# A change to a kernel

A Trainium2 kernel in Tile. Each change is traced through the code before it is run; then its result is given, and at the end why.

## The inputs

From the reference program:

~~~python
D_MODEL = 1024
BATCH = 1
SEQ = 128
DEPTH = 2
DEC_BATCH = 1
DEC_SEQ = 1024
PAST_LEN = 128
GRID_W = 64
HEAD_DIM = 64
N_ATT_HEADS = 4
ATT_WIDTH = N_ATT_HEADS * 2 * HEAD_DIM
N_FOURIER_GROUPS = 4
FOURIER_GROUP_DIM = 64
FOURIER_WIDTH = N_FOURIER_GROUPS * FOURIER_GROUP_DIM
N_GMLP_HEADS = 4
GMLP_HEAD_DIM = 64
GMLP_WIDTH = N_GMLP_HEADS * GMLP_HEAD_DIM
CHUNK = 128
MIX_WIDTH = ATT_WIDTH + FOURIER_WIDTH + GMLP_WIDTH
IN_WIDTH = 4 * ATT_WIDTH + 2 * FOURIER_WIDTH + 3 * GMLP_WIDTH
ROPE_THETA = 10000.0
DEEPNORM_ALPHA = (2.0 * DEPTH) ** 0.25
DEEPNORM_BETA = (8.0 * DEPTH) ** -0.25
LN_EPS = 1e-5
RMS_EPS = 1e-5
BLOCK_Q = 128
kernel_name = 'hybrid_diffattn_fnet_gmlp_flow_step'
_drawn_inputs = setup_inputs
def setup_inputs(seed: int = 0) -> dict:
    key = jax.random.key(seed)
    ks = jax.random.split(key, 20)
    f32 = jnp.float32
    def nrm(k, shape, s):
        return jax.random.normal(k, shape, f32) * s
    return {
        'x_prompt': nrm(ks[0], (BATCH, SEQ, D_MODEL), 1.0),
        'x_sample': nrm(ks[1], (DEC_BATCH, DEC_SEQ, D_MODEL), 1.0),
        'c': nrm(ks[2], (DEC_BATCH, D_MODEL), 1.0),
        'cache_k': nrm(ks[3], (DEC_BATCH, DEPTH, N_ATT_HEADS, PAST_LEN, 2 * HEAD_DIM), 1.0),
        'cache_v': nrm(ks[4], (DEC_BATCH, DEPTH, N_ATT_HEADS, PAST_LEN, 2 * HEAD_DIM), 1.0),
        'c_ctx': nrm(ks[5], (D_MODEL,), 1.0),
        'w_ada': nrm(ks[6], (DEPTH, D_MODEL, 3 * D_MODEL), D_MODEL ** -0.5),
        'b_ada': nrm(ks[7], (DEPTH, 3 * D_MODEL), 0.02),
        'w_in': nrm(ks[8], (DEPTH, D_MODEL, IN_WIDTH), D_MODEL ** -0.5),
        'w_out': nrm(ks[9], (DEPTH, MIX_WIDTH, D_MODEL), DEEPNORM_BETA * MIX_WIDTH ** -0.5),
        'lam_q1': nrm(ks[10], (DEPTH, HEAD_DIM), 0.1),
        'lam_k1': nrm(ks[11], (DEPTH, HEAD_DIM), 0.1),
        'lam_q2': nrm(ks[12], (DEPTH, HEAD_DIM), 0.1),
        'lam_k2': nrm(ks[13], (DEPTH, HEAD_DIM), 0.1),
        'subln_w': 1.0 + nrm(ks[14], (DEPTH, 2 * HEAD_DIM), 0.02),
        'fourier_w': nrm(ks[15], (DEPTH, N_FOURIER_GROUPS, FOURIER_GROUP_DIM, FOURIER_GROUP_DIM), FOURIER_GROUP_DIM ** -0.5),
        'gmlp_ws': nrm(ks[16], (DEPTH, N_GMLP_HEADS, CHUNK, CHUNK), CHUNK ** -0.5),
        'gmlp_bs': nrm(ks[17], (DEPTH, N_GMLP_HEADS, CHUNK), 0.02),
        'ln_g': 1.0 + nrm(ks[18], (DEPTH, D_MODEL), 0.02),
        'ln_b': nrm(ks[19], (DEPTH, D_MODEL), 0.02),
    }
def setup_inputs(seed=0):
    import zlib
    import numpy as np
    out = dict(_drawn_inputs(seed))
    spreads = {}
    factors = {'cache_k': 6.319,
     'cache_v': 5.984,
     'lam_q1': 8.0,
     'lam_k1': 8.0,
     'lam_q2': 5.034,
     'lam_k2': 4.164,
     'subln_w': 8.0,
     'gmlp_bs': 8.0}
    for name, (base, spread) in spreads.items():
        noise = np.random.default_rng([zlib.crc32(name.encode()), seed]).standard_normal(out[name].shape)
        drawn = base * np.exp(spread * noise) if base else spread * noise
        out[name] = __import__('jax').numpy.asarray(drawn.astype(out[name].dtype))
    for name, factor in factors.items():
        out[name] = (out[name] * factor).astype(out[name].dtype)
    return out
~~~

## The kernel

This version passes the check below. Parts that the changes do not touch are left out, as marked.

~~~python
import math
from contextlib import ExitStack
import numpy as np
import concourse.bass as bass
import concourse.tile as tile
from concourse import mybir
from concourse._compat import with_exitstack
F32 = mybir.dt.float32
F32R = mybir.dt.float32r
AF = mybir.ActivationFunctionType
ALU = mybir.AluOpType
AX = mybir.AxisListType
D = 1024
L = 2
H = 4
SEQ_S = 1024
SEQ_P = 128
NT = 9
TOK = 1152
CH = 384
KT = 8
ALPHA = (2.0 * L) ** 0.25
LN_EPS = 1e-5
RMS_EPS = 1e-5
LAM_INIT = [0.8 - 0.6 * math.exp(-0.3 * l) for l in range(L)]
SWAP = [k ^ 16 for k in range(32)]
PACE = 2
SHARE = [1, 1, 1, 1]
EARLY, LATE = 200, 0
MODS_POOL = (1, 5)
MHEAD = 2
MFILL = 500
START_X = (1, 2, 0, 1, 1, 1, 1, 2)
START_W = (0, 0, 1, 2, 0, 0, 0, 0)
H_POOL = ()
AFF = 3
NACT = ()
NEARLY = 6
SPLIT = ()
FILL = [1500, 1500, 1700, 3000]
U_Q, U_K, U_V, U_G, U_F, U_GF, U_U, U_VM, U_GM = 0, 4, 8, 12, 16, 18, 20, 22, 24
X_TAGS = {"wr": ("wraw", "woraw", "wada", "tabr", "mr", "ba"), "z": ("zz", "sh", "gt", "vT", "gmt", "gmg", "fot", "vs", "bd", "pqp", "ws", "kc", "vc", "Pp", "modacc"), "Q": ("Q", "bdr", "wsr", "h32"),
          "sq": ("sq", "wft", "dftp", "msq", "bds", "cb", "cs4")}
X_BUFS = {"wr": 2, "z": 3, "Q": 2, "sq": 3, "X": 2}
X_TAGS = {n: t for t, names in X_TAGS.items() for n in names}
def f(ap):
    return ap.bitcast(F32)
@with_exitstack
def backbone_step(ctx, tc, xs, xp, cT, w_ada, b_ada, w_in, w_out, ckT, cv, lamv, wf, wsT, bsT,
                  ln_g, ln_b, cst, rope, dft, y_s, y_p, new_k, new_v):
    nc = tc.nc
    pe, dve, act, pool, sp = nc.tensor, nc.vector, nc.scalar, nc.gpsimd, nc.sync
    cp = ctx.enter_context(tc.tile_pool(name="cp", bufs=1))
    hp = ctx.enter_context(tc.tile_pool(name="hp", bufs=1))
    wp = ctx.enter_context(tc.tile_pool(name="wp", bufs=3))
    bp = ctx.enter_context(tc.tile_pool(name="bp", bufs=1))
    st = ctx.enter_context(tc.tile_pool(name="st", bufs=4))
    ps = ctx.enter_context(tc.tile_pool(name="ps", bufs=1, space=bass.MemoryType.PSUM))
    dr = ctx.enter_context(tc.tile_pool(name="dr", bufs=1, space=bass.MemoryType.DRAM))
    def psS(shape=(128, 3, 512), name="S"):
        return ps.tile(list(shape), F32, name=name, tag="S", bufs=2)
    def psM(shape=(128, 512), name="mm"):
        return ps.tile(list(shape), F32, name=name, tag="mm", bufs=2)
    def tW(shape, name="w", dt=F32R):
        return wp.tile(list(shape), dt, name=name, tag="W", bufs=3)
    def tX(shape, name="x", dt=F32):
        tag = X_TAGS.get(name, "X")
        return wp.tile(list(shape), dt, name=name, tag=tag, bufs=X_BUFS[tag])
    def tB(tag, shape, name, dt=F32R):
        return bp.tile(list(shape), dt, name=name, tag=tag, bufs=2)
    def tR(shape=(128, TOK), name="r", dt=F32):
        return bp.tile(list(shape), dt, name=name, tag="R", bufs=3)
    def tP(shape=(128, TOK), name="p", dt=F32):
        return bp.tile(list(shape), dt, name=name, tag="P", bufs=3)
    def tA(shape=(128, 2, NT, 256), name="a", dt=F32R):
        return bp.tile(list(shape), dt, name=name, tag="A", bufs=1)
    def small(shape, name, bufs=3, dt=F32):
        return st.tile(list(shape), dt, name=name, tag=name, bufs=bufs)
    cs = cp.tile([128, 256], F32, name="cs")
    sp.dma_start(cs, cst[:, 0:256])
    ident, onesm = cs[:, 0:128], cs[:, 128:256]
    rp = cp.tile([128, 2, SEQ_S], F32, name="rp")
    epsr = cp.tile([128, 1], F32, name="epsr")
    halfn = cp.tile([128, 1], F32, name="halfn")
    dve.memset(epsr, RMS_EPS)
    dve.memset(halfn, -0.5)
    sel2 = cp.tile([128, 2, 2], F32, name="sel2")
    dve.memset(sel2, 0.0)
    for c in range(2):
        dve.memset(sel2[:, c, c:c + 1], 1.0)
    csil = cp.tile([128, KT, 2], F32, name="csil")
    cs4 = tX([128, KT, 4], "cs4", F32R)
    cb = tX([128, 34], "cb")
    modT = [cp.tile([128, 2, KT, 2], F32, name=f"modT{l}") for l in range(L)]
    gate_d = dr.tile([L, 2, D], F32, name="gate_d")
    x1_d = [dr.tile([128, D], F32, name=f"x1_{t}") for t in range(NT)]
    mix_d = [dr.tile([128, NT, 6, 128], F32, name=f"mix_{l}") for l in range(L)]
    neglam = cp.tile([128, L], F32, name="neglam")
    subs = cp.tile([128, L], F32, name="subs")
    def silu_c():
        sp.dma_start(cb, cT)
        c_in = cb[:, 0:16]
        e = tX([128, KT * 2], "gt")
        t = act.activation(e, c_in, AF.Tanh, scale=0.5)
        with tc.issue_after(t.ins):
            act.preload_act_table_set("natural_log_exp_and_others")
        dve.tensor_scalar(e, e, 0.5, 0.5, op0=ALU.mult, op1=ALU.add)
        c2 = csil.rearrange("p k c -> p (k c)")
        dve.tensor_tensor(c2, c_in, e, op=ALU.mult)
        dve.tensor_copy(cs4[:, :, 0:2], csil)
        dve.tensor_tensor(cs4[:, :, 2:4], csil, f(cs4[:, :, 0:2]), op=ALU.subtract)
    def small_consts():
        lt = tB("K", [128, 512], "lamt", F32)
        sp.dma_start(lt, lamv.partition_broadcast(128))
        pr = tB("V", [128, 256], "lamp", F32)
        dve.tensor_tensor(pr, lt[:, 0:256], lt[:, 256:512], op=ALU.mult)
        s = tX([128, 4], "gt")
        dve.tensor_reduce(s, pr.rearrange("p (a d) -> p a d", a=4), axis=AX.X, op=ALU.add)
        act.activation(s, s, AF.Exp)
        for l in range(L):
            dve.scalar_tensor_tensor(neglam[:, l:l + 1], s[:, L + l:L + l + 1], -LAM_INIT[l], s[:, l:l + 1],
                                     op0=ALU.add, op1=ALU.subtract)
            dve.tensor_scalar(subs[:, l:l + 1], cb[:, 32 + l:33 + l], -0.5 * (1.0 - LAM_INIT[l]), None, op0=ALU.mult)
    def mods_bias(l, part):
        ba = tX([2, D], "ba")
        sp.dma_start(ba, b_ada[l, part * D:(part + 1) * D].partition_broadcast(2))
        return ba
    def mods_finish(l, part, acc, ba):
        for n in range(2):
            dve.tensor_tensor(ba[:, n * 512:(n + 1) * 512], acc[n], ba[:, n * 512:(n + 1) * 512], op=ALU.add)
        if part == 2:
            sp.dma_start(gate_d[l], ba)
            return
        pt = psM((128, KT, 2), "modt")
        for kt in range(KT):
            pe.transpose(pt[:, kt, :], ba[:, kt * 128:(kt + 1) * 128], ident[0:2, 0:2])
        if part == 1:
            dve.tensor_scalar(modT[l][:, 1], pt, 1.0, None, op0=ALU.add)
        else:
            dve.tensor_copy(modT[l][:, 0], pt)
    def mods(l, part):
        acc = [tX([128, D], "macc") for _ in range(2)]
        for kt in range(KT):
# ... lines 144 to 157 left out
        for n in range(2):
            for c in range(2):
                pe.matmul(mres[:, n], lhsT=sel2[:, c], rhs=acc[c][:, n * 512:(n + 1) * 512], start=c == 0, stop=c == 1)
        mods_finish(l, part, [mres[:, n] for n in range(2)], ba)
        yield 1000
    def norm_stats(src):
        bs = small([128, 2, 6], "bns")
        for i in range(2):
            dve.bn_stats(bs[:, i], src[:, i * 512:(i + 1) * 512])
        mv = small([128, 2], "mv")
        dve.bn_aggr(mv, bs)
        rs = small([128, 2], "rs")
        dve.tensor_scalar(rs[:, 0:1], mv[:, 1:2], LN_EPS, None, op0=ALU.add)
        pool.tensor_tensor(rs[:, 1:2], rs[:, 0:1], halfn, op=ALU.pow)
        return mv[:, 0:1], rs[:, 1:2]
    def normalize(dst, src, on_act=False):
        mu, rstd = norm_stats(src)
        if on_act:
            nb = small([128, 1], "nb")
            dve.scalar_tensor_tensor(nb, mu, -1.0, rstd, op0=ALU.mult, op1=ALU.mult)
            act.activation(dst, src, AF.Identity, bias=nb, scale=rstd)
        else:
            dve.tensor_scalar(dst, src, mu, rstd, op0=ALU.subtract, op1=ALU.mult)
    def load_x0(t):
        if t in (5, 6, 8):
            xn = tX((128, D), "x0") if t == 5 else tB("K" if t == 6 else "V", (128, D), "x0", F32)
        else:
            xn = (tR if t % 2 else tP)((128, D), "x0")
        sp.dma_start(xn, xp if t == 8 else xs[t * 128:(t + 1) * 128])
        return xn
    Hc = {}
    def new_h():
        for c in range(3):
            Hc[c] = hp.tile([128, 2, KT, CH], F32R, name=f"H{c}", tag=f"H{c}", bufs=1)
    def make_h(l, t, xn):
        cnd = 1 if t == 8 else 0
        c, o = t // 3, (t % 3) * 128
        for half in range(2):
            ks = slice(half * 4, half * 4 + 4)
            h32 = tX([128, 4, 128], "h32")
            pt = psS((128, 4, 128), "xt")
            for j in range(4):
                kt = half * 4 + j
                pe.transpose(pt[:, j, :], xn[:, kt * 128:(kt + 1) * 128], ident)
            for j in range(4):
                kt = half * 4 + j
                sc, sh = modT[l][:, 1, kt, cnd:cnd + 1], modT[l][:, 0, kt, cnd:cnd + 1]
                if half == 0 or l:
                    act.activation(h32[:, j], pt[:, j], AF.Identity, bias=sh, scale=sc)
                else:
                    dve.tensor_scalar(h32[:, j], pt[:, j], sc, sh, op0=ALU.mult, op1=ALU.add)
            hi, lo = Hc[c][:, 0, ks, o:o + 128], Hc[c][:, 1, ks, o:o + 128]
            act.activation(hi, h32, AF.Copy)
            pool.tensor_tensor(lo, h32, f(hi), op=ALU.subtract)
    def make_h_pair(l, c, kp, xs3):
        h32 = tX([128, 2, CH], "h32")
        if c == 1 and kp % 2 == 0:
            pts = [psM((128, CH), "xt") for _ in range(2)]
        else:
            pt = psS((128, 2, 512), "xt")
            pts = [pt[:, 0, :CH], pt[:, 1, :CH]]
        for j in range(2):
            kt = 2 * kp + j
            pt = pts[j]
            for i, xn in enumerate(xs3):
                pe.transpose(pt[:, i * 128:(i + 1) * 128], xn[:, kt * 128:(kt + 1) * 128], ident)
            for cnd, sl in ((0, slice(0, 256 if c == 2 else CH)), (1, slice(256, CH))):
                if cnd == 0 or c == 2:
                    sc, sh = modT[l][:, 1, kt, cnd:cnd + 1], modT[l][:, 0, kt, cnd:cnd + 1]
                    if j and c >= AFF:
                        dve.tensor_scalar(h32[:, j, sl], pt[:, sl], sc, sh, op0=ALU.mult, op1=ALU.add)
                    else:
                        act.activation(h32[:, j, sl], pt[:, sl], AF.Identity, bias=sh, scale=sc)
        ks = slice(2 * kp, 2 * kp + 2)
        hi, lo = Hc[c][:, 0, ks], Hc[c][:, 1, ks]
        act.activation(hi, h32, AF.Copy)
        (pool if c * 4 + kp in H_POOL else dve).tensor_tensor(lo, h32, f(hi), op=ALU.subtract)
    def start(proj):
        raw = [hp.tile([128, 3, KT, 256], F32, name="wa", tag=f"H{c}", bufs=1) for c in (1, 2)]
        raw.append(tA((128, 2, KT, 256), "wa", F32))
        raw = [r[:, i] for r in raw for i in range(r.shape[1])]
        xn = []
        Hc[0] = hp.tile([128, 2, KT, CH], F32R, name="H0", tag="H0", bufs=1)
        z = psS(name="z")
        def project(q):
            for kt in (2 * q, 2 * q + 1):
                for i in range(3):
                    for n, (a, b) in enumerate(((0, 0), (0, 1), (1, 0))):
                        pe.matmul(z[:, i, :CH], lhsT=proj.w[i][:, a, kt, :], rhs=Hc[0][:, b, kt, :],
                                  start=kt == 0 and n == 0, stop=kt == KT - 1 and n == 2)
        for q in range(4):
            cols = slice(q * 256, q * 256 + 256)
            for part in (1, 0):
# ... lines 251 to 258 left out
                        normalize(xn[-1], xn[-1], on_act=len(xn) in NACT)
                for _ in range(START_W[b]):
                    proj.load_to(proj.loaded, "wraw2" if proj.loaded else "wraw")
                n = 4 if b in SPLIT else 2
                acc = psM((n, 256), "macc")
                if b in SPLIT:
                    for hf in range(2):
                        hl = tB("KV"[hf], (128, 2, 4, 256), "was")
                        split(hl[:, 0], hl[:, 1], w[:, 4 * hf:4 * hf + 4], dve)
                        for e, m in ((0, 4), (1, 2)):
                            for k in range(4):
                                kt = 4 * hf + k
                                pe.matmul(acc[0:m], lhsT=cs4[:, kt, 0:m], rhs=hl[:, e, k],
                                          start=kt == e == 0, stop=e == 1 and kt == KT - 1)
                else:
                    for kt in range(KT):
                        pe.matmul(acc, lhsT=csil[:, kt, :], rhs=w[:, kt], start=kt == 0, stop=kt == KT - 1)
                sb = tX([n, 256], "modacc")
                act.activation(sb, acc, AF.Copy)
                pt = psM((128, 2, n), "modt")
                for j in range(2):
                    pe.transpose(pt[:, j], sb[:, j * 128:(j + 1) * 128], ident[0:n, 0:n])
                m = modT[0][:, part, 2 * q:2 * q + 2]
                bias = cb[:, 16 + part * KT + 2 * q:18 + part * KT + 2 * q].unsqueeze(2).to_broadcast([128, 2, 2])
                dve.scalar_tensor_tensor(m, pt[:, :, 0:2], float(part), bias, op0=ALU.add, op1=ALU.add)
                if n == 4:
                    dve.tensor_tensor(m, m, pt[:, :, 2:4], op=ALU.add)
            make_h_pair(0, 0, q, xn[:3])
            if q:
                project(q - 1)
                proj.units[q - 1].begin()
        project(3)
        sp.dma_start(rp, rope)
        for c in (1, 2):
            Hc[c] = hp.tile([128, 2, KT, CH], F32R, name=f"H{c}", tag=f"H{c}", bufs=1)
        late = []
        for i in range(NEARLY, 6):
            normalize(xn[i], xn[i], on_act=i + 1 in NACT)
# ... lines 297 to 303 left out
        for _ in proj.gen(range(0, 3), together=True, chunks=(1,)):
# ... lines 305 to 307 left out
        for kp in range(4):
            make_h_pair(0, 2, kp, xn[6:9])
    def load_unit(l, u, hi, lo, eng=pool, name="wraw"):
        raw = tX([128, KT, 128], name)
        sp.dma_start(raw, w_in[l, u].rearrange("p (k m) -> p k m", k=KT))
        act.activation(hi, raw, AF.Copy)
        eng.tensor_tensor(lo, raw, f(hi), op=ALU.subtract)
    def load_w128(l, u, name="wraw"):
        w = tW([128, 2, KT, 128], "w128")
        load_unit(l, u, w[:, 0], w[:, 1], name=name)
        return w
    def load_w256(l, u):
        whi, wlo = tW([128, KT, 256], "whi"), tW([128, KT, 256], "wlo")
        for j in range(2):
            load_unit(l, u + j, whi[:, :, j * 128:(j + 1) * 128], wlo[:, :, j * 128:(j + 1) * 128], dve if j else pool)
        return whi, wlo
    def mm_dims(w, c, late=None):
        z = psM((128, CH), "z")
        n = 0
        for kt in range(KT):
            for a, b in ((0, 0), (0, 1), (1, 0)):
                pe.matmul(z, lhsT=w[:, a, kt, :], rhs=Hc[c][:, b, kt, :], start=n == 0, stop=n == 23)
                n += 1
            if kt == 3 and late:
                late()
            yield 486
        return z
# ... lines 335 to 351 left out
    def silu_to(dst, z, tmp):
        act.activation(tmp, z, AF.Exp, scale=-1.0)
        act.activation(tmp, tmp, AF.Ln, bias=1.0)
        act.activation(tmp, tmp, AF.Exp, scale=-1.0)
        dve.tensor_tensor(dst, z, tmp, op=ALU.mult)
    def rotate(z, c, scale, dst, prompt):
# ... lines 358 to 369 left out
        return dst
    def split_k(K, sl, src):
        for m, a, b in ((0, 0, 64), (1, 64, 0)):
            act.activation(K[a:a + 64, m, sl], src[a:a + 64], AF.Copy)
            pool.tensor_tensor(K[b:b + 64, m, sl], src[a:a + 64], f(K[a:a + 64, m, sl]), op=ALU.subtract)
    res = {}
    class KUnit:
        def __init__(self, l, h):
            self.u = (l, U_K + h)
            self.l, self.h = l, h
        def begin(self):
            K = self.K = tB("K", [128, 2, TOK], "K")
            kp = self.kp = small([128, 128], "kp", 2)
            kc = tX([128, 128], "kc")
            sp.dma_start(kc, ckT[self.l, self.h])
            split_k(K, slice(SEQ_S, TOK), kc)
            res["k", self.l, self.h] = K, kp
        def chunk(self, c, z):
            r = rotate(z, c, 1.0, None, self.kp)
            split_k(self.K, slice(c * CH, c * CH + r.shape[1]), r)
            if c == 2:
                sp.dma_start(new_k[self.l, self.h], self.kp)
    class QUnit:
        def __init__(self, l, h):
            self.u = (l, U_Q + h)
            self.key = ("q", l, h)
        def begin(self):
            self.r, self.p = tR(name="qr"), small([128, 128], "qp", 2)
            res[self.key] = self.r, self.p
        def chunk(self, c, z):
            rotate(z, c, 0.125, self.r, self.p)
    class VUnit:
        def __init__(self, l, h):
            self.u = (l, U_V + h)
            self.l, self.h = l, h
        def begin(self):
            V = self.V = tB("V", [128, 2, NT, 128], "V")
            self.vp = small([128, 128], "vp", 2)
            vc = tX([128, 128], "vc")
            sp.dma_start(vc, cv[self.l, self.h])
            act.activation(V[:, 0, 8], vc, AF.Copy)
            pool.tensor_tensor(V[:, 1, 8], vc, f(V[:, 0, 8]), op=ALU.subtract)
            res["v", self.l, self.h] = V, self.vp
        def chunk(self, c, z):
            vT = tX([128, CH], "vT")
            act.activation(vT, z, AF.Copy)
            return lambda: self.turn(c, vT)
        def turn(self, c, vT):
            V = self.V
# ... lines 419 to 429 left out
        def __init__(self, l, u, key):
            self.u = (l, u)
            self.key = key
        def begin(self):
            self.gs = res[self.key] = tR(name="gs")
        def chunk(self, c, z):
            silu_to(self.gs[:, c * CH:(c + 1) * CH], z, tX([128, CH], "gt"))
    finished = set()
    class Units:
        def __init__(self, units):
            self.units, self.w, self.loaded = units, {}, 0
        def load_to(self, i, name="wraw"):
            while self.loaded <= min(i, len(self.units) - 1):
                self.w[self.loaded] = load_w128(*self.units[self.loaded].u, name)
                self.loaded += 1
        def gen(self, which, together=False, chunks=(0, 1, 2)):
            late = None
            for g in ([which] if together else [[i] for i in which]):
                self.load_to(g[-1])
                if chunks[0] == 0:
                    for i in g:
                        self.units[i].begin()
                for c in chunks:
                    for i in g:
                        z = yield from mm_dims(self.w[i], c, late)
                        with tc.high_priority(offset=LATE):
                            late = self.units[i].chunk(c, z)
                        if c == chunks[0] and i == g[0]:
                            self.load_to(g[-1] + 1)
                        yield 0
                for i in g if chunks[-1] == 2 else ():
                    del self.w[i]
                    finished.add(self.units[i].u)
            if late:
                late()
    class Stream:
        def __init__(self, *gens):
            self.gens, self.debt = list(gens), 0.0
        def fill(self, ns):
            self.debt += ns
            while self.gens and self.debt > 0:
                try:
                    self.debt -= next(self.gens[0])
                except StopIteration:
                    self.gens.pop(0)
            if not self.gens:
                self.debt = 0.0
        def until(self, *units):
            while self.gens and not finished.issuperset(units):
                self.debt = 0.0
                self.fill(1)
        def drain(self):
            self.fill(float("inf"))
            self.debt = 0.0
    def softmax_diff(l, p1, p2, zz, name):
        rz = small([128, 2], "rz")
        dve.reciprocal(rz, zz)
        pool.tensor_scalar(p2, p2, rz[:, 1:2], neglam[:, l:l + 1], op0=ALU.mult, op1=ALU.mult)
        return dve.scalar_tensor_tensor(p1, p1, rz[:, 0:1], p2, op0=ALU.mult, op1=ALU.add)
    def square_o(o, n):
        sq = tX([128, 256], "sq")
        act.activation(sq[:, :n], o, AF.Square)
        return sq
    def finish_o(l, o, ms, sq, n, gs, sl):
        pe.matmul(ms, lhsT=onesm, rhs=sq[:, :n], start=True, stop=True)
        dve.scalar_tensor_tensor(gs[:, sl], o, subs[:, l:l + 1], gs[:, sl], op0=ALU.mult, op1=ALU.mult)
        m = tX([128, 256], "msq")[:, :n]
        act.activation(m, ms, AF.Identity, bias=epsr)
# ... lines 498 to 503 left out
    class Head:
        def __init__(self, l, h):
            self.l, self.h = l, h
            (self.K, self.kp), (self.qr, self.qp) = (res.pop((n, l, h)) for n in "kq")
        def begin_values(self):
            (self.V, self.vp), self.gs = (res.pop((n, self.l, self.h)) for n in "vg")
        def pack(self, p):
            qr, qs = self.qr, slice(p * 256, p * 256 + 256)
            Q = self.Q = tX([128, 3, 256], "Q", F32R)
# ... lines 513 to 519 left out
        def score(self, Q, i, m, zz):
            S, K = psS(), self.K
# ... lines 522 to 531 left out
            P = tP(name="P")
# ... lines 533 to 535 left out
        def transpose(self, i, a):
            if i % 2 == 0:
                self.A = tA()
            T = psS((128, 3, 4, 128), "T")
            ql = slice((i % 2) * 128, (i % 2) * 128 + 128)
            for kt in range(NT):
                pe.transpose(T[:, kt // 3, kt % 3, :], a[:, kt * 128:(kt + 1) * 128], ident)
            hi = self.A[:, 0, :, ql].rearrange("p (c k) q -> p c k q", c=3)
            lo = self.A[:, 1, :, ql].rearrange("p (c k) q -> p c k q", c=3)
            act.activation(hi, T[:, :, 0:3], AF.Copy)
            dve.tensor_tensor(lo, T[:, :, 0:3], f(hi), op=ALU.subtract)
        def values(self, p):
            pv = psS((128, 2, 256), "pv")
            for kt in range(NT):
                for e, (a, b) in enumerate(((0, 0), (0, 1), (1, 0))):
                    pe.matmul(pv[:, 0, :], lhsT=self.V[:, a, kt, :], rhs=self.A[:, b, kt, :],
                              start=kt == 0 and e == 0, stop=kt == 8 and e == 2)
            sq = square_o(pv[:, 0], 256)
            return lambda: finish_o(self.l, pv[:, 0], pv[:, 1], sq, 256, self.gs, slice(p * 256, (p + 1) * 256))
        def store(self):
            sp.dma_start(mix_d[self.l][:, :, self.h, :], self.gs.rearrange("p (t k) -> p t k", t=NT))
        def prompt(self):
# ... lines 558 to 560 left out
            P = tX([128, 2, 128], "Pp")
            for m in range(2):
                S = psM((128, 128), "sp")
# ... lines 564 to 580 left out
    def attention(l, fill):
# ... lines 582 to 585 left out
        for n in range(8 * H + 2):
            h, i = min(n // 8, H - 1), n % 8
            if n < 8 * H:
# ... lines 589 to 592 left out
                if i % 2 == 0:
                    Q = Qn
# ... lines 595 to 639 left out
    TG = [[0, 1], [2, 3], [4, 5], [6, 7], [8]]
# ... lines 641 to 674 left out
    def local_f(l):
        ff = [tX((128, 4, 256), "ff") for _ in range(2)]
        fp = small([128, 1, 256], "fp", 1)
        res["f", l] = ff, fp
        w = load_w256(l, U_F)
        for ts in TG:
            z = yield from mm_tok(w, ts)
            t = ts[0] % 4
            act.activation(fp if ts[0] == 8 else ff[ts[0] // 4][:, t:t + 2], z, AF.Copy)
    def local_gmlp(l):
        ug, vm = (res.pop((n, l)) for n in ("u", "vm"))
        bs = small([128, H], "bs", 1)
        sp.dma_start(bs, bsT[l])
        vr = tA((128, 2, NT, 256), "vr")
        for j in range(2):
            cj = slice(j * 128, (j + 1) * 128)
            ws = tX([128, 2, 128], "ws")
            sp.dma_start(ws, wsT[l, :, 2 * j:2 * j + 2])
            wsr = tX([128, 2, 2, 128], "wsr", F32R)
            split(wsr[:, 0], wsr[:, 1], ws)
            split(vr[:, 0, :, cj], vr[:, 1, :, cj], vm[:, :, cj], dve if j else pool)
            mg = tP((128, NT, 128), "mg")
            for hh in range(2):
                h = 2 * j + hh
                ch = slice(h * 64, (h + 1) * 64)
                for t0, t1 in ((0, 5), (5, 9)):
                    s = psS((128, t1 - t0, 64), "sg")
                    for n, (a, b) in enumerate(((0, 0), (0, 1), (1, 0))):
                        pe.matmul(s, lhsT=wsr[:, a, hh, :], rhs=vr[:, b, t0:t1, ch], start=n == 0, stop=n == 2)
                    dve.scalar_tensor_tensor(mg[:, t0:t1, hh * 64:(hh + 1) * 64], s, bs[:, h:h + 1],
                                             ug[:, t0:t1, ch], op0=ALU.add, op1=ALU.mult)
                    yield 400
            mt = tP((128, NT, 128), "mt")
            pt = psS((128, 3, 4, 128), "mtt")
            for t in range(NT):
                pe.transpose(pt[:, t // 3, t % 3], mg[:, t], ident)
            act.activation(mt.rearrange("p (a t) k -> p a t k", a=3), pt[:, :, 0:3], AF.Copy)
            sp.dma_start(mix_d[l][:, :, 4 + j, :], mt)
            yield 1000
    def split(hi, lo, src, eng=None):
        act.activation(hi, src, AF.Copy)
        (eng or pool).tensor_tensor(lo, src, f(hi), op=ALU.subtract)
    def fourier_weights(l, j):
        wt = tX([128, 64], "wft")
        sp.dma_start(wt, wf[l, j])
        bd = tX([128, 2, 128], "bd")
        pool.memset(bd, 0.0)
        pw = psS((128, 2, 64), "pw")
        bds = tX([128, 2, 128], "bds")
        sp.dma_start(bds, cst[:, 256:512].rearrange("p (q k) -> p q k", q=2))
        for q in range(2):
            pe.matmul(pw[:, q], lhsT=bds[:, q], rhs=wt, start=True, stop=True)
        for g in range(2):
            r = slice(64 * g, 64 * g + 64)
            dve.tensor_copy(bd[r, :, 64 * g:64 * g + 64], pw[r])
        bdr = tX([128, 2, 2, 128], "bdr", F32R)
        split(bdr[:, 0], bdr[:, 1], bd)
        return bdr
    def fourier_tables(l, eo, tab):
        for hf in range(2):
            raw = tX((128, 2, 512), "tabr")
            sp.dma_start(raw, dft[eo, hf].rearrange("p (a n) -> p a n", a=2))
            sl = slice(2 * hf, 2 * hf + 2)
            split(tab[0][:, sl], tab[1][:, sl], raw, dve if hf else pool)
    PASSES = ((0, 0), (0, 1), (1, 0))
    def local_fourier(l):
        gsf = [res.pop(("gf", l, j)) for j in range(2)]
        ff, fp = res.pop(("f", l))
        tab = {1: (tB("K", [128, 4, 512], "tabk"), tB("V", [128, 4, 512], "tabv"))}
        fourier_tables(l, 1, tab[1])
        yield 0
        bdr, fo = [], []
        for j in range(2):
            cj = slice(j * 128, (j + 1) * 128)
            w = tW((128, 4, 4, 128), "fo")
            fo.append(w)
            for eo, op in ((1, ALU.subtract), (0, ALU.add)):
                t = tX((128, 4, 128), "fot")
                dve.tensor_tensor(t, ff[0][:, :, cj], ff[1][:, :, cj], op=op)
                split(w[:, 2 * eo], w[:, 2 * eo + 1], t)
            yield 0
        ta = tA((128, 2, 4, 512), "taba")
        tab[0] = ta[:, 0], ta[:, 1]
        fourier_tables(l, 0, tab[0])
        dftp = tX((128, 256), "dftp")
        sp.dma_start(dftp, cst[:, 512:768])
        for j in range(2):
            cj = slice(j * 128, (j + 1) * 128)
            bdr = fourier_weights(l, j)
            w = fo[j]
            PQ = tW((128, 2, 2, 2, 256), "PQ")
            F = res["F", l, j] = tR(name="F")
            sp_ = psS((128, 256), "dftp")
            pe.matmul(sp_, lhsT=fp[:, 0, cj], rhs=dftp, start=True, stop=True)
            pq = tX((128, 2, 256), "pqp", F32R)
# ... lines 770 to 784 left out
            for b in range(2):
                dve.tensor_copy(e512[:, b], f(PQ[:, b, 1, 0, 0:1]).to_broadcast([128, 2]))
                dve.memset(f(PQ[:, b, 1, 0, 0:1]), 0.0)
            uv = psS((128, 3, 512), "uv")
            for n, (a, b) in enumerate(PASSES):
                pe.matmul(uv[:, 2, 128:130], lhsT=bdr[:, a, 0], rhs=e512[:, b], start=n == 0, stop=n == 2)
            for q in range(2):
                for n, (a, b) in enumerate(PASSES):
                    pe.matmul(uv[:, q], lhsT=bdr[:, a, q], rhs=PQ[:, b, q], start=n == 0, stop=n == 2)
            n = 0
            for q in range(2):
                for a, b in PASSES:
                    pe.matmul(uv[:, 2, 0:128], lhsT=bdr[:, a, q], rhs=pq[:, b, q * 128:(q + 1) * 128],
                              start=n == 0, stop=n == 5)
                    n += 1
            yield 2500
            U = uv[:, 0].rearrange("p (e k) -> p e k", e=2)
            vs = tX((128, 2, 256), "vs")
            act.activation(vs, uv[:, 1].rearrange("p (e k) -> p e k", e=2), AF.Copy)
            act.activation(F[:, 512:513], uv[:, 2, 128:129], AF.Copy)
            act.activation(F[:, SEQ_S:], uv[:, 2, 0:128], AF.Copy)
            dve.tensor_tensor(F[:, 0:512].rearrange("p (k e) -> p e k", e=2), U, vs, op=ALU.add)
            dve.tensor_tensor(F[:, 1022:513:-2], U[:, 0, 1:], vs[:, 0, 1:], op=ALU.subtract)
            dve.tensor_tensor(F[:, 1023:512:-2], U[:, 1], vs[:, 1], op=ALU.subtract)
            (pool if j == 0 else dve).tensor_tensor(F, F, gsf[j], op=ALU.mult)
    def load_w_out(l):
        wo = {}
        def load(kt, hi, lo):
            raw = tX((128, D), "woraw")
            sp.dma_start(raw, w_out[l, kt * 128:(kt + 1) * 128, :])
            split(hi, lo, raw, dve if kt % 2 else pool)
            wo[kt] = hi, lo
        for kt, tg in ((0, "V"), (1, "K")):
            t = tB(tg, [128, 2, D], "wob")
            load(kt, t[:, 0], t[:, 1])
            yield 0
        yield "proj"
        h2 = hp.tile([128, 6, D], F32R, name="wo2", tag="H2", bufs=1)
        for i, kt in enumerate((2, 3, 6)):
            load(kt, h2[:, 2 * i], h2[:, 2 * i + 1])
            yield 0
        yield "fourier"
        t = tB("V", [128, 2, D], "wob")
        load(7, t[:, 0], t[:, 1])
        ta = tA((128, 4, D), "woa")
        for i, kt in enumerate((4, 5)):
            load(kt, ta[:, 2 * i], ta[:, 2 * i + 1])
        return wo
    MIX = (0, 1, 2, 3, 6, 7, 4, 5)
    def out_proj(l, wo):
        gate = tR((128, D), "gate")
        ln = tB("K", [128, 2, D], "ln", F32)
        lng, lnb = ln[:, 0], ln[:, 1]
        sp.dma_start(gate, gate_d[l, 0:1, :].partition_broadcast(128))
        sp.dma_start(lng, ln_g[l:l + 1].partition_broadcast(128))
        sp.dma_start(lnb, ln_b[l:l + 1].partition_broadcast(128))
        F = [res.pop(("F", l, j)) for j in range(2)]
        if l + 1 < L:
            new_h()
        for t in (0, 1, 2, 3, 4, 5, 8, 6, 7):
            mr = tX((128, 6, 128), "mr")
            sp.dma_start(mr, mix_d[l][:, t])
            x = tP((128, D), "xr")
            sp.dma_start(x, x1_d[t] if l else (xp if t == 8 else xs[t * 128:(t + 1) * 128]))
            mx = tW((128, 2, KT, 128), "mx")
            split(mx[:, 0, 0:6], mx[:, 1, 0:6], mr, dve if t == 8 else pool)
            for j in range(2):
                split(mx[:, 0, 6 + j], mx[:, 1, 6 + j], F[j][:, t * 128:(t + 1) * 128])
            r = tX((128, D), "rr")
            for n in range(2):
                z = psM((128, 512), "y")
                ns = slice(n * 512, (n + 1) * 512)
                i = 0
                for k, kt in enumerate(MIX):
                    for a, b in PASSES:
                        pe.matmul(z, lhsT=mx[:, a, k, :], rhs=wo[kt][b][:, ns], start=i == 0, stop=i == 23)
                        i += 1
                dve.tensor_tensor(r[:, ns], z, gate[:, ns], op=ALU.mult)
                dve.scalar_tensor_tensor(r[:, ns], x[:, ns], ALPHA, r[:, ns], op0=ALU.mult, op1=ALU.add)
            if t in (5, 8):
                c = 1 if t == 5 else 0
                sp.dma_start(gate, gate_d[l, c:c + 1, :].partition_broadcast(128))
            normalize(r, r, on_act=True)
            pool.tensor_tensor(r, r, lng, op=ALU.mult)
            dve.tensor_tensor(r, r, lnb, op=ALU.add)
            if l + 1 < L:
                sp.dma_start(x1_d[t], r)
                normalize(x, r, on_act=True)
                make_h(l + 1, t, x)
            else:
                sp.dma_start(y_p if t == 8 else y_s[t * 128:(t + 1) * 128], r)
    def projection(l):
        units = []
        for h in range(H):
            units += [KUnit(l, h), VUnit(l, h), QUnit(l, h), GUnit(l, U_G + h, ("g", l, h))]
        return Units(units)
    silu_c()
    proj = projection(0)
    start(proj)
    for l in range(L):
# ... lines 885 to 890 left out
        with tc.manual_schedule(engines={mybir.EngineType.PE}):
            for n, (h, step) in enumerate(attention(l, fill)):
                fill.fill(FILL[h] * SHARE[step])
                if h >= MHEAD:
                    extra.fill(MFILL)
        extra.drain()
        fill.drain()
        wo = load_w_out(l)
        post = Stream(local_gmlp(l))
        fill.gens.append(Units([GUnit(l, U_GF + j, ("gf", l, j)) for j in range(2)]).gen(range(2)))
        fill.fill(1000)
        four = None
        while fill.gens:
            post.fill(700)
            fill.fill(1500)
        post.drain()
        four = Stream(local_fourier(l))
        four.drain()
        try:
            while True:
                next(wo)
        except StopIteration as e:
            wo = e.value
        out_proj(l, wo)
def _constants():
    g = np.arange
    cst = np.zeros((128, 768), np.float32)
    cst[:, 0:128] = np.eye(128)
    cst[:, 128:256] = 1.0 / 128
    a = 2 * np.pi * (np.outer(g(64), g(64)) % 64) / 64
    for i in range(2):
        s = slice(64 * i, 64 * i + 64)
        cst[s, 256 + 64 * i:320 + 64 * i] = np.cos(a)
        cst[s, 384 + 64 * i:448 + 64 * i] = -np.sin(a)
    a = 2 * np.pi * (np.outer(g(128), g(128)) % 128) / 128
    cst[:, 512:640] = np.cos(a) / math.sqrt(128 * 64)
    cst[:, 640:768] = np.sin(a) / math.sqrt(128 * 64)
    inv = (np.float32(10000.0) ** (-g(16, dtype=np.float32) / np.float32(16))).astype(np.float32)
    tok = g(SEQ_S)
    rope = np.zeros((128, 2, SEQ_S), np.float32)
    for p in range(128):
        ax, half, fr = (p % 64) // 32, (p % 32) // 16, p % 16
        pos = (tok // 64 if ax == 0 else tok % 64).astype(np.float32)
        ang = (pos * inv[fr]).astype(np.float32).astype(np.float64)
        rope[p, 0] = np.cos(ang)
        rope[p, 1] = np.sin(ang) * (1 if half else -1)
    l = g(512)[:, None]
    dft = np.zeros((2, 512, 512), np.float64)
    for eo in range(2):
        k = (2 * g(256) + eo)[None, :]
        a = 2 * np.pi * ((l * k) % 1024) / 1024
        dft[eo, :, :256] = np.cos(a) / 256
        dft[eo, :, 256:] = np.sin(a) / 256
    dft[0, :, 256] = np.where(g(512) % 2, -1.0, 1.0) / 256
    dft = dft.astype(np.float32)
    d = dft.reshape(2, 2, 2, 128, 512).transpose(0, 1, 3, 2, 4).reshape(2, 2, 128, 1024)
    return cst, rope, d
def kernel(**inputs):
# ... lines 949 to 976 left out
    args = [nc.dram_tensor(k, v.shape, mybir.dt.from_np(v.dtype), kind="ExternalInput").ap()
            for k, v in arrays.items()]
    args += [nc.dram_tensor(f"out_{k}_dram", s, F32, kind="ExternalOutput").ap() for k, s in outs.items()]
# ... lines 980 to 985 left out
~~~

## The check

Each version is built for the chip and then run in the instruction-level simulator with its race detector on. The run must end, and the outputs must be finite and agree with the reference within bounds. A version can fail by a data race, a semaphore race, a deadlock, NaN or inf, wrong values, a read of memory that it has not written, or a refusal by the build. The simulator fills memory that was never written with NaN and refuses most reads of bytes that still belong to an earlier tile. Tile gives a tile its slot at its first write; tiles of one tag take their slots in the order in which the code first writes them, while other ready work may be reordered; a deadlock over slots is found when the kernel is built. The race detector takes semaphore waits and drains, with what follows from them, as order. Queue order serves between TensorE's matmuls and transposes, except in the row-tile case below; on another engine it does not order a compute instruction's write after an earlier compute instruction's read, whatever the distance. It also counts as data races, when nothing orders them, two engines on one PSUM bank and 32-partition quadrant, reads included; two matmuls from different row tiles of one tiling mode into one bank and quadrant; and two Pool instructions in which different Q7 cores both read or both write the same 16 partitions, the cores being counted from each operand's start partition. A wait on an engine's compute instruction covers its earlier compute instructions. Most reads of SBUF or PSUM bytes last written under another tensor's name are refused, padding included.

## Change 1, to the kernel above

~~~diff
--- before.py
+++ after.py
@@ -30,17 +30,18 @@
 MODS_POOL = (1, 5)
 MHEAD = 2
 MFILL = 500
+MIX_AT = 5
+W_AT = (0, 1, 2, 3, 4, 15)
 START_X = (1, 2, 0, 1, 1, 1, 1, 2)
 START_W = (0, 0, 1, 2, 0, 0, 0, 0)
 H_POOL = ()
 AFF = 3
 NACT = ()
 NEARLY = 6
-SPLIT = ()
 FILL = [1500, 1500, 1700, 3000]
 U_Q, U_K, U_V, U_G, U_F, U_GF, U_U, U_VM, U_GM = 0, 4, 8, 12, 16, 18, 20, 22, 24
 X_TAGS = {"wr": ("wraw", "woraw", "wada", "tabr", "mr", "ba"), "z": ("zz", "sh", "gt", "vT", "gmt", "gmg", "fot", "vs", "bd", "pqp", "ws", "kc", "vc", "Pp", "modacc"), "Q": ("Q", "bdr", "wsr", "h32"),
-          "sq": ("sq", "wft", "dftp", "msq", "bds", "cb", "cs4")}
+          "sq": ("sq", "wft", "dftp", "msq", "bds", "cb")}
 X_BUFS = {"wr": 2, "z": 3, "Q": 2, "sq": 3, "X": 2}
 X_TAGS = {n: t for t, names in X_TAGS.items() for n in names}
 def f(ap):
@@ -89,7 +90,6 @@
     for c in range(2):
         dve.memset(sel2[:, c, c:c + 1], 1.0)
     csil = cp.tile([128, KT, 2], F32, name="csil")
-    cs4 = tX([128, KT, 4], "cs4", F32R)
     cb = tX([128, 34], "cb")
     modT = [cp.tile([128, 2, KT, 2], F32, name=f"modT{l}") for l in range(L)]
     gate_d = dr.tile([L, 2, D], F32, name="gate_d")
@@ -107,8 +107,6 @@
         dve.tensor_scalar(e, e, 0.5, 0.5, op0=ALU.mult, op1=ALU.add)
         c2 = csil.rearrange("p k c -> p (k c)")
         dve.tensor_tensor(c2, c_in, e, op=ALU.mult)
-        dve.tensor_copy(cs4[:, :, 0:2], csil)
-        dve.tensor_tensor(cs4[:, :, 2:4], csil, f(cs4[:, :, 0:2]), op=ALU.subtract)
     def small_consts():
         lt = tB("K", [128, 512], "lamt", F32)
         sp.dma_start(lt, lamv.partition_broadcast(128))
@@ -186,9 +184,8 @@
         sp.dma_start(xn, xp if t == 8 else xs[t * 128:(t + 1) * 128])
         return xn
     Hc = {}
-    def new_h():
-        for c in range(3):
-            Hc[c] = hp.tile([128, 2, KT, CH], F32R, name=f"H{c}", tag=f"H{c}", bufs=1)
+    def new_h(c):
+        Hc[c] = hp.tile([128, 2, KT, CH], F32R, name=f"H{c}", tag=f"H{c}", bufs=1)
     def make_h(l, t, xn):
         cnd = 1 if t == 8 else 0
         c, o = t // 3, (t % 3) * 128
@@ -237,7 +234,7 @@
         raw.append(tA((128, 2, KT, 256), "wa", F32))
         raw = [r[:, i] for r in raw for i in range(r.shape[1])]
         xn = []
-        Hc[0] = hp.tile([128, 2, KT, CH], F32R, name="H0", tag="H0", bufs=1)
+        new_h(0)
         z = psS(name="z")
         def project(q):
             for kt in (2 * q, 2 * q + 1):
@@ -259,30 +256,17 @@
                         normalize(xn[-1], xn[-1], on_act=len(xn) in NACT)
                 for _ in range(START_W[b]):
                     proj.load_to(proj.loaded, "wraw2" if proj.loaded else "wraw")
-                n = 4 if b in SPLIT else 2
-                acc = psM((n, 256), "macc")
-                if b in SPLIT:
-                    for hf in range(2):
-                        hl = tB("KV"[hf], (128, 2, 4, 256), "was")
-                        split(hl[:, 0], hl[:, 1], w[:, 4 * hf:4 * hf + 4], dve)
-                        for e, m in ((0, 4), (1, 2)):
-                            for k in range(4):
-                                kt = 4 * hf + k
-                                pe.matmul(acc[0:m], lhsT=cs4[:, kt, 0:m], rhs=hl[:, e, k],
-                                          start=kt == e == 0, stop=e == 1 and kt == KT - 1)
-                else:
-                    for kt in range(KT):
-                        pe.matmul(acc, lhsT=csil[:, kt, :], rhs=w[:, kt], start=kt == 0, stop=kt == KT - 1)
-                sb = tX([n, 256], "modacc")
+                acc = psM((2, 256), "macc")
+                for kt in range(KT):
+                    pe.matmul(acc, lhsT=csil[:, kt, :], rhs=w[:, kt], start=kt == 0, stop=kt == KT - 1)
+                sb = tX([2, 256], "modacc")
                 act.activation(sb, acc, AF.Copy)
-                pt = psM((128, 2, n), "modt")
+                pt = psM((128, 2, 2), "modt")
                 for j in range(2):
-                    pe.transpose(pt[:, j], sb[:, j * 128:(j + 1) * 128], ident[0:n, 0:n])
-                m = modT[0][:, part, 2 * q:2 * q + 2]
+                    pe.transpose(pt[:, j], sb[:, j * 128:(j + 1) * 128], ident[0:2, 0:2])
                 bias = cb[:, 16 + part * KT + 2 * q:18 + part * KT + 2 * q].unsqueeze(2).to_broadcast([128, 2, 2])
-                dve.scalar_tensor_tensor(m, pt[:, :, 0:2], float(part), bias, op0=ALU.add, op1=ALU.add)
-                if n == 4:
-                    dve.tensor_tensor(m, m, pt[:, :, 2:4], op=ALU.add)
+                dve.scalar_tensor_tensor(modT[0][:, part, 2 * q:2 * q + 2], pt, float(part), bias,
+                                         op0=ALU.add, op1=ALU.add)
             make_h_pair(0, 0, q, xn[:3])
             if q:
                 project(q - 1)
@@ -290,7 +274,7 @@
         project(3)
         sp.dma_start(rp, rope)
         for c in (1, 2):
-            Hc[c] = hp.tile([128, 2, KT, CH], F32R, name=f"H{c}", tag=f"H{c}", bufs=1)
+            new_h(c)
         late = []
         for i in range(NEARLY, 6):
             normalize(xn[i], xn[i], on_act=i + 1 in NACT)
@@ -737,13 +721,12 @@
             sl = slice(2 * hf, 2 * hf + 2)
             split(tab[0][:, sl], tab[1][:, sl], raw, dve if hf else pool)
     PASSES = ((0, 0), (0, 1), (1, 0))
-    def local_fourier(l):
-        gsf = [res.pop(("gf", l, j)) for j in range(2)]
+    def fourier_prepare(l):
         ff, fp = res.pop(("f", l))
         tab = {1: (tB("K", [128, 4, 512], "tabk"), tB("V", [128, 4, 512], "tabv"))}
         fourier_tables(l, 1, tab[1])
         yield 0
-        bdr, fo = [], []
+        fo, bdr = [], []
         for j in range(2):
             cj = slice(j * 128, (j + 1) * 128)
             w = tW((128, 4, 4, 128), "fo")
@@ -751,17 +734,24 @@
             for eo, op in ((1, ALU.subtract), (0, ALU.add)):
                 t = tX((128, 4, 128), "fot")
                 dve.tensor_tensor(t, ff[0][:, :, cj], ff[1][:, :, cj], op=op)
-                split(w[:, 2 * eo], w[:, 2 * eo + 1], t)
+                split(w[:, 2 * eo], w[:, 2 * eo + 1], t, pool if eo else dve)
+            yield 0
+        for j in range(2):
+            bdr.append(fourier_weights(l, j))
             yield 0
         ta = tA((128, 2, 4, 512), "taba")
         tab[0] = ta[:, 0], ta[:, 1]
         fourier_tables(l, 0, tab[0])
+        res["four", l] = fo, bdr, tab, fp
+        yield 0
+    def local_fourier(l):
+        gsf = [res.pop(("gf", l, j)) for j in range(2)]
+        fo, bdr, tab, fp = res.pop(("four", l))
         dftp = tX((128, 256), "dftp")
         sp.dma_start(dftp, cst[:, 512:768])
         for j in range(2):
             cj = slice(j * 128, (j + 1) * 128)
-            bdr = fourier_weights(l, j)
-            w = fo[j]
+            w, bd = fo[j], bdr[j]
             PQ = tW((128, 2, 2, 2, 256), "PQ")
             F = res["F", l, j] = tR(name="F")
             sp_ = psS((128, 256), "dftp")
@@ -786,17 +776,17 @@
                 dve.tensor_copy(e512[:, b], f(PQ[:, b, 1, 0, 0:1]).to_broadcast([128, 2]))
                 dve.memset(f(PQ[:, b, 1, 0, 0:1]), 0.0)
             uv = psS((128, 3, 512), "uv")
-            for n, (a, b) in enumerate(PASSES):
-                pe.matmul(uv[:, 2, 128:130], lhsT=bdr[:, a, 0], rhs=e512[:, b], start=n == 0, stop=n == 2)
-            for q in range(2):
-                for n, (a, b) in enumerate(PASSES):
-                    pe.matmul(uv[:, q], lhsT=bdr[:, a, q], rhs=PQ[:, b, q], start=n == 0, stop=n == 2)
             n = 0
             for q in range(2):
                 for a, b in PASSES:
-                    pe.matmul(uv[:, 2, 0:128], lhsT=bdr[:, a, q], rhs=pq[:, b, q * 128:(q + 1) * 128],
+                    pe.matmul(uv[:, 2, 0:128], lhsT=bd[:, a, q], rhs=pq[:, b, q * 128:(q + 1) * 128],
                               start=n == 0, stop=n == 5)
                     n += 1
+            for n, (a, b) in enumerate(PASSES):
+                pe.matmul(uv[:, 2, 128:130], lhsT=bd[:, a, 0], rhs=e512[:, b], start=n == 0, stop=n == 2)
+            for q in range(2):
+                for n, (a, b) in enumerate(PASSES):
+                    pe.matmul(uv[:, q], lhsT=bd[:, a, q], rhs=PQ[:, b, q], start=n == 0, stop=n == 2)
             yield 2500
             U = uv[:, 0].rearrange("p (e k) -> p e k", e=2)
             vs = tX((128, 2, 256), "vs")
@@ -806,32 +796,32 @@
             dve.tensor_tensor(F[:, 0:512].rearrange("p (k e) -> p e k", e=2), U, vs, op=ALU.add)
             dve.tensor_tensor(F[:, 1022:513:-2], U[:, 0, 1:], vs[:, 0, 1:], op=ALU.subtract)
             dve.tensor_tensor(F[:, 1023:512:-2], U[:, 1], vs[:, 1], op=ALU.subtract)
-            (pool if j == 0 else dve).tensor_tensor(F, F, gsf[j], op=ALU.mult)
+            dve.tensor_tensor(F, F, gsf[j], op=ALU.mult)
     def load_w_out(l):
-        wo = {}
         def load(kt, hi, lo):
             raw = tX((128, D), "woraw")
             sp.dma_start(raw, w_out[l, kt * 128:(kt + 1) * 128, :])
             split(hi, lo, raw, dve if kt % 2 else pool)
-            wo[kt] = hi, lo
+            return {kt: (hi, lo)}
         for kt, tg in ((0, "V"), (1, "K")):
             t = tB(tg, [128, 2, D], "wob")
-            load(kt, t[:, 0], t[:, 1])
-            yield 0
-        yield "proj"
+            yield load(kt, t[:, 0], t[:, 1])
         h2 = hp.tile([128, 6, D], F32R, name="wo2", tag="H2", bufs=1)
         for i, kt in enumerate((2, 3, 6)):
-            load(kt, h2[:, 2 * i], h2[:, 2 * i + 1])
-            yield 0
-        yield "fourier"
+            yield load(kt, h2[:, 2 * i], h2[:, 2 * i + 1])
         t = tB("V", [128, 2, D], "wob")
-        load(7, t[:, 0], t[:, 1])
+        yield load(7, t[:, 0], t[:, 1])
         ta = tA((128, 4, D), "woa")
         for i, kt in enumerate((4, 5)):
-            load(kt, ta[:, 2 * i], ta[:, 2 * i + 1])
-        return wo
+            yield load(kt, ta[:, 2 * i], ta[:, 2 * i + 1])
     MIX = (0, 1, 2, 3, 6, 7, 4, 5)
-    def out_proj(l, wo):
+    def load_mix(l, t, first=False):
+        mr = tX((128, 6, 128), "mr0" if first else "mr")
+        sp.dma_start(mr, mix_d[l][:, t])
+        mx = hp.tile([128, 2, KT, 128], F32R, name="mx0", tag="H1", bufs=1) if first else tW((128, 2, KT, 128), "mx")
+        split(mx[:, 0, 0:6], mx[:, 1, 0:6], mr, dve if t == 8 else pool)
+        return mx
+    def out_proj(l, wo, mx):
         gate = tR((128, D), "gate")
         ln = tB("K", [128, 2, D], "ln", F32)
         lng, lnb = ln[:, 0], ln[:, 1]
@@ -839,15 +829,11 @@
         sp.dma_start(lng, ln_g[l:l + 1].partition_broadcast(128))
         sp.dma_start(lnb, ln_b[l:l + 1].partition_broadcast(128))
         F = [res.pop(("F", l, j)) for j in range(2)]
-        if l + 1 < L:
-            new_h()
         for t in (0, 1, 2, 3, 4, 5, 8, 6, 7):
-            mr = tX((128, 6, 128), "mr")
-            sp.dma_start(mr, mix_d[l][:, t])
+            if t:
+                mx = load_mix(l, t)
             x = tP((128, D), "xr")
             sp.dma_start(x, x1_d[t] if l else (xp if t == 8 else xs[t * 128:(t + 1) * 128]))
-            mx = tW((128, 2, KT, 128), "mx")
-            split(mx[:, 0, 0:6], mx[:, 1, 0:6], mr, dve if t == 8 else pool)
             for j in range(2):
                 split(mx[:, 0, 6 + j], mx[:, 1, 6 + j], F[j][:, t * 128:(t + 1) * 128])
             r = tX((128, D), "rr")
@@ -870,6 +856,8 @@
             if l + 1 < L:
                 sp.dma_start(x1_d[t], r)
                 normalize(x, r, on_act=True)
+                if t % 3 == 0:
+                    new_h(t // 3)
                 make_h(l + 1, t, x)
             else:
                 sp.dma_start(y_p if t == 8 else y_s[t * 128:(t + 1) * 128], r)
@@ -895,23 +883,23 @@
                     extra.fill(MFILL)
         extra.drain()
         fill.drain()
-        wo = load_w_out(l)
-        post = Stream(local_gmlp(l))
+        wo, w_out_parts = {}, load_w_out(l)
+        post = Stream(local_gmlp(l), fourier_prepare(l))
         fill.gens.append(Units([GUnit(l, U_GF + j, ("gf", l, j)) for j in range(2)]).gen(range(2)))
         fill.fill(1000)
-        four = None
         while fill.gens:
             post.fill(700)
             fill.fill(1500)
         post.drain()
-        four = Stream(local_fourier(l))
-        four.drain()
-        try:
-            while True:
-                next(wo)
-        except StopIteration as e:
-            wo = e.value
-        out_proj(l, wo)
+        four = local_fourier(l)
+        for n, _ in enumerate(four):
+            if n == MIX_AT:
+                mx = load_mix(l, 0, first=True)
+            if n in W_AT:
+                wo.update(next(w_out_parts))
+        for w in w_out_parts:
+            wo.update(w)
+        out_proj(l, wo, mx)
 def _constants():
     g = np.arange
     cst = np.zeros((128, 768), np.float32)
~~~

### Trace

1. The diff, in order.
- Constants: `MIX_AT = 5`, `W_AT = (0, 1, 2, 3, 4, 15)` are new; `SPLIT` and the `cs4` entry of tag "sq" go.
- `cs4` tile and its two DVE writes go.
- `new_h()` over three chunks becomes `new_h(c)`, tags H0, H1, H2, bufs=1 each.
- `start`: the `SPLIT` branch goes, `acc` is (2, 256), `pt` is (128, 2, 2); H tiles come from `new_h(c)`.
- `local_fourier` is cut in two: `fourier_prepare` (tags K, V, W, wr, z, Q, sq, A, and S in PSUM) and the rest. The `uv` matmul groups change order, and `F*gsf` is always on DVE.
- `load_w_out` yields dicts (tags V, K, H2, V, A).
- `load_mix`: the first `mx` goes into tag H1, its raw tile into tag "X" (`mr0` is not in `X_TAGS`).
- `out_proj`: `mx` is passed in; `new_h(t // 3)` only when `t % 3 == 0`.
- The main loop interleaves the weight loads with `local_fourier`.

2. Does anything still read `cs4` or `SPLIT`? `SPLIT = ()` made `b in SPLIT` false on every trip, so `n` was 2 and the `hl` and `n == 4` paths never ran. The replacement writes `modT[0][:, part, 2*q:2*q+2]`, [128, 2, 2], from `pt` of the same shape with `bias` broadcast to [128, 2, 2]. It is the operation that ran before. No printed line names `cs4` afterwards. Closed.

3. `uv` groups. `uv` is (128, 3, 512) fp32, three banks. In bank 2, columns 0:128 and 128:130 hold two groups. The new order runs six matmuls into 0:128 with start at n == 0, stop at n == 5, then three into 128:130 with their own start. The second start clears the bank's written bits but not its data, as the Trainium skill's PSUM page states, and by then the first group has had its last matmul. The groups do not interleave. Columns 0:128 keep their sums. Sound.

4. Does `fourier_prepare` deliver what `local_fourier` takes? `res["four", l] = fo, bdr, tab, fp` is set before its last `yield 0`; `post.drain()` runs the generator to its end before `local_fourier(l)` is iterated. `bdr` now holds two tiles of tag "Q" with 2 slots, each live until the `uv` matmuls of its `j`. The next printed "Q" tile is `h32` in `make_h`, reached only in `out_proj`, after those matmuls. The printed parts show no third one between.

5. `load_w_out`, by count: kt 0, 1, then 2, 3, 6, then 7, then 4 and 5, eight yields. In the loop n = 0..4 take the first five and n = 15 the sixth; the trailing `for` takes the rest, and any not yet taken. Tag "K": `tabk`, `wob`, then `ln`; tag "V": `tabv`, `wob`, then the second `wob` at n = 15. That third V tile needs `tabv` released. The yields of `local_fourier` between `pqp` and `e512` are left out, so where n = 5 and n = 15 fall is not visible; no finding is taken from this.

6. `mx0` in tag H1. Its predecessor is `Hc[1]` of the layer, last read by `mm_dims`, or by left-out readers drained with `extra` and `fill`. Its successor is `new_h(1)` at t = 3, first written in `make_h(1, 3, x)`. `mx0` is last read by the t = 0 matmuls, which do not wait on t = 3. No cycle in H1.

7. `new_h` in `out_proj` at l = 0. The loop is `for t in (0, 1, 2, 3, 4, 5, 8, 6, 7)`, and `make_h` uses `c, o = t // 3, (t % 3) * 128`. By hand:
- t = 0: 0 % 3 == 0, `new_h(0)`, writes H0 at o = 0. t = 1, 2 follow into the same tile.
- t = 3: `new_h(1)`, writes at o = 0; t = 4, 5 follow.
- t = 8: 8 % 3 == 2, no `new_h`. `make_h` takes c = 2, o = 256 and writes `Hc[2][:, 0, ks, 256:384]` and the lo part.
- t = 6: `new_h(2)` makes a new tile; writes o = 0. t = 7 writes o = 128.
So which tile is `Hc[2]` at t = 8?

8. The printed assignment before it is in `start`: `for c in (1, 2): new_h(c)`. `load_w_out` makes `h2` with `hp.tile(..., name="wo2", tag="H2", bufs=1)` and does not assign `Hc[2]`. So at t = 8 `Hc[2]` is still layer 0's input tile. Tag H2, one slot, sees three tiles: old H2, `wo2`, new H2. The old version called `new_h()` for all three chunks before the loop, so t = 8 wrote the newest tile there.

9. What does the late write do to the slot? A tile's release depends on all its accessors. The old H2 therefore is held until `act.activation(hi, h32, AF.Copy)` and the Pool subtraction of t = 8 are done. `wo2`, whose first write is the split of kt = 2, gets the slot only after that.

10. What does the t = 8 write need? `h32` comes from transposes of `x`, written by `normalize(x, r, on_act=True)`; `r` comes from `z`, accumulated over `MIX`, which includes kt 2, 3 and 6, that is `wo[2]`, `wo[3]`, `wo[6]` in `h2`. Those matmuls need `wo2` written. The ring is: first write of `wo2` → release of old H2 → `make_h(1, 8, x)` → `y` matmuls of t = 8 → `wo2`. Could reordering break it? Every link is a data dependence or the single slot, so no order of ready work helps. In fact the t = 0 matmuls already need `wo2` and would never start.

11. Correction to the reach of step 9: were the slot somehow handed on early, the t = 8 values would land under the old name. The new H2 would then lack columns 256:384 in layer 1, where `mm_dims` reads `Hc[2][:, b, kt, :]` in full. That is a second fault of the same line, met only if the first is not.

12. Weighing: the ring in H2 is formed from printed lines, is certain on every schedule, and is found while slots are given out at build. The unwritten columns come later. The unseen yield positions stay open and do not decide. The forecast is a deadlock found by the build, from `if t % 3 == 0: new_h(t // 3)` against the order 8, 6, 7.

Verdict before the run: it deadlocks (chance of passing: 3 in 100).

### Result

The version deadlocked.

~~~text
DeadlockException: Deadlock detected!
Tile xr_6566 (needed by I-6567, InstDMACopy from kernel.py::836) is waiting for a slot of tag 'P' of pool 'bp' (bufs=3); all of that tag's slots are held by xr_6220, xr_6336, xr_6451.
Tile woraw_6081 (needed by I-6082, InstDMACopy from kernel.py::803) is waiting for a slot of tag 'wr' of pool 'wp' (bufs=2); all of that tag's slots are held by woraw_6067, woraw_6074.
Tile wo2_6066 (needed by I-6069, InstActivation from kernel.py::699) is waiting for a slot of tag 'H2' of pool 'hp' (bufs=1); all of that tag's slots are held by H2_479.
Tile K_7272 (needed by I-7276, InstActivation from kernel.py::357) is waiting for a slot of tag 'K' (without tag= or offset=, a tile's tag is its name) of pool 'bp' (bufs=2); all of that tag's slots are held by ln_6216, wob_6058.
If the tiles on a line above must be live at the same time, raise bufs= for their tag or give some of them another tag.
  line 968, in kernel: with tile.TileContext(nc, schedule_with_timeline_sim=True) as tc:
~~~

## Trying a fix

Steps 7 to 10 found it: wo2_6066 waits for the one H2 slot, held by H2_479, layer 0's Hc[2], because t = 8 precedes t = 6. The P, wr and K waits follow. The new tile has to be made at t = 8.

~~~diff
--- before.py
+++ after.py
@@ -857,5 +857,5 @@
                 sp.dma_start(x1_d[t], r)
                 normalize(x, r, on_act=True)
-                if t % 3 == 0:
+                if t in (0, 3, 8):
                     new_h(t // 3)
                 make_h(l + 1, t, x)
~~~

The old H2 no longer has a late write, so wo2 can take the slot. The new H2 gets its first write at t = 8 and receives tiles 8, 6 and 7. It must wait for the wo2 matmuls of t = 6 and 7, which can run ahead of that write as in the passing kernel. H1 still changes hands at t = 3. A race or slot fault in the unseen Fourier yields is the remaining risk, judged small. Chance of passing: 84 in 100.

The patched version passed the check.

The pass confirms the ring in H2: with the new tile made at t = 8, the build gives out every slot, and no race or wrong value shows in the simulator; the patched version was not run on a chip. The patch cures the fault for the check and gives up no part of the change. By the printed code, running t = 6 before t = 8 should do too, but the `gate` reloads would have to move with it; that was not run.

## Why change 1 failed

A tile's release depends on all its accessors, in whichever iteration they stand, and tag H2 has one slot. That rule, which step 9 states, decides the case. Before the change, `new_h()` made all three chunks' tiles ahead of the loop, so the order 8, 6, 7 gave the old tile no late write.

On a chip. The build stops while the instructions are being ordered, so no program exists and nothing reaches a chip.

The trace in hindsight. Step 7, walking t = 8 before t = 6, decided it; steps 8 to 10 close the ring.

Two slips leave the ring standing.
- Step 8's "sees three tiles": over the whole kernel H2 gets five, namely `wa` in `start`, `H2`, `wo2`, the new `H2`, and layer 1's `wo2`.
- Step 10's "would never start": `MIX` begins 0, 1, so the first six of each group's 24 matmuls read no `wo2`; kt 2 is the first that does.

Step 11's unwritten columns never came to a run; the patched version writes them into the new tile at t = 8. Step 5's doubt about V is settled by the pass: the third V tile gets its slot. Steps 4 and 6 leaned partly on unseen lines, and the pass bears them out.

To carry over. When a change makes a tile per chunk inside a loop instead of before it, walk the loop's real order and check that the first index to touch each chunk is the one that makes the tile; otherwise a write lands in the old tile and is missing from the new one, and it holds the old tile's slot longer, which deadlocks where the write depends on a tile that waits for that slot.
